# A change to a kernel

A Trainium2 kernel in Tile. Each change is traced through the code before it is run; then its result is given, and at the end why.

## The inputs

From the reference program:

~~~python
D_MODEL = 1024
BATCH = 1
SEQ = 512
DEPTH = 1
D_MIX = D_MODEL
D_REC = D_MIX // 2
D_ATT = D_MIX - D_REC
N_LRU_BLOCKS = 8
LRU_BLOCK = D_REC // N_LRU_BLOCKS
LRU_C = 8.0
CONV_WIDTH = 4
HEAD_DIM = 64
N_HEADS = D_ATT // HEAD_DIM
DILATED_PATTERNS = ((128, 1), (512, 4), (2048, 16))
ROPE_THETA = 10000.0
NORM_EPS = 1e-6
NEG_INF = -1e30
D_IN_PROJ = 2 * D_REC + 4 * D_ATT
SPLIT_IDX = (D_REC, 2 * D_REC, 2 * D_REC + D_ATT, 2 * D_REC + 2 * D_ATT, 2 * D_REC + 3 * D_ATT)
DEPTH_2 = 2
GRID_W = 64
CTX_LEN = 256
Q_BLOCK = 128
EPS = 1e-6
N_MOD = 6
A_HEADS = D_MODEL // 256
A_VDIM = 2 * HEAD_DIM
B_HEADS = D_MODEL // 128
B_KV_HEADS = B_HEADS // 4
B_GROUP = B_HEADS // B_KV_HEADS
A_Q = A_HEADS * 2 * HEAD_DIM
A_K = A_HEADS * 2 * HEAD_DIM
A_V = A_HEADS * A_VDIM
B_Q = B_HEADS * HEAD_DIM
B_K = B_KV_HEADS * HEAD_DIM
B_V = B_KV_HEADS * HEAD_DIM
EVEN_SPLITS = [A_Q, A_Q + A_K, A_Q + A_K + A_V, A_Q + A_K + A_V + B_Q, A_Q + A_K + A_V + B_Q + B_K]
MLA_NOPE = 64
def setup_inputs(seed=0):
    out = dict(first_inputs(seed))
    for name, value in second_inputs(seed + 1).items():
        if name != "x":
            out[name + "_2"] = value
    return out
def setup_inputs(seed=0):
    import zlib
    import numpy as np
    out = dict(_drawn_inputs(seed))
    spreads = {}
    factors = {'conv_b': 4.05,
     'b_rg_a': 8.0,
     'b_rg_x': 8.0,
     'b_ada_2': 4.578,
     'norm_mix_2': 3.808,
     'a_qk_norm_2': 6.244,
     'diff_lambda_2': 4.528,
     'a_subln_2': 2.972,
     'b_qk_norm_2': 8.0,
     'mla_q_norm_2': 8.0,
     'mla_kv_norm_2': 5.1,
     'mla_qk_norm_2': 8.0}
    for name, (base, spread) in spreads.items():
        noise = np.random.default_rng([zlib.crc32(name.encode()), seed]).standard_normal(out[name].shape)
        drawn = base * np.exp(spread * noise) if base else spread * noise
        out[name] = __import__('jax').numpy.asarray(drawn.astype(out[name].dtype))
    for name, factor in factors.items():
        out[name] = (out[name] * factor).astype(out[name].dtype)
    return out
~~~

## The kernel

This version passes the check below. Parts that the changes do not touch are left out, as marked.

~~~python
import math
from functools import partial
import numpy as np
import concourse.bass as bass
from concourse import mybir
F32 = mybir.dt.float32
F32R = mybir.dt.float32r
BF16 = mybir.dt.bfloat16
I32 = mybir.dt.int32
U32 = mybir.dt.uint32
AF = mybir.ActivationFunctionType
OP = mybir.AluOpType
AX = mybir.AxisListType.X
PSUM = bass.MemoryType.PSUM
DRAM = bass.MemoryType.DRAM
D = 1024
S = 512
C = 256
# ... lines 19 to 28 left out
    at, out = 0, {}
# ... lines 30 to 59 left out
def arrange(i):
    col = lambda a: np.asarray(a).reshape(-1, 128).T
    p = {"norm_pre": col(i["norm_pre"]),
# ... lines 63 to 66 left out
         "q_norm": col(i["mla_q_norm_2"]), "kv_norm": col(i["mla_kv_norm_2"]), "c": col(i["c"]),
# ... lines 68 to 70 left out
    a = {"cols": np.concatenate([p[k] for k, _ in COLS], 1),
         "rows": np.concatenate([np.asarray(r[k]).reshape(1, -1) for k, _ in ROWS], 1),
         "pos": np.asarray(i["positions"]).reshape(4, 128).T,
         "x": np.asarray(i["x"])[0], "ctx": np.asarray(i["ctx_2"])[0]}
    a.update(constants())
# ... lines 76 to 83 stand in the diff
        for g, cuts in enumerate(groups):
            p = np.concatenate([w[:, :, c:c + n] for c, n in cuts], 2)
            a[f"{k}_{g}"] = p.transpose(1, 0, 2)
    for k in ("w_ada_2", "b_ada_2", "norm_ffn_2", "w_router_2", "w_exp_gate_2", "w_exp_up_2", "w_exp_down_2"):
        a[k] = np.asarray(i[k])
    return {k: np.ascontiguousarray(v) for k, v in a.items()}
class Pipe:
    def __init__(self, lag=2):
        self.lag, self.units = lag, []
    def emit(self, i):
        for s, back in ((2, self.lag + 1), (0, 0), (1, self.lag)):
            if 0 <= i - back < len(self.units):
                self.units[i - back][s]()
    def push(self, *stages):
        self.units.append(stages)
        self.emit(len(self.units) - 1)
    def flush(self):
        n = len(self.units)
        for i in range(n, n + self.lag + 1):
            self.emit(i)
        self.units = []
def weave(*streams):
    live = [[0.5 / n, 1.0 / n, g] for g, n in streams]
    while live:
        x = min(live, key=lambda z: z[0])
        if next(x[2], True) is None:
            x[0] += x[1]
            yield
        else:
            live.remove(x)
def chain(*gens):
    for g in gens:
        yield from g
def pause(n):
    for _ in range(n):
        yield
def drain(gen):
    while True:
        try:
            next(gen)
        except StopIteration as e:
            return e.value
def take(gen, n):
    for _ in range(n):
        if next(gen, True) is not None:
            return
        yield
class Kernel:
    def __init__(self, tc, ins):
        self.tc, self.nc, self.I = tc, tc.nc, ins
        self.const = self.pool("const")
        self.dram = self.pool("dram", space=DRAM)
        self.small = self.pool("small", 4)
        self.ev = 0
        self.setup()
    def pool(self, name, bufs=1, side="left", space=None):
        kw = {"side": side} if space is None else {"space": space}
        return self.tc.alloc_tile_pool(name=name, bufs=bufs, reuse_waits="pool" if space is DRAM else "tile", **kw)
    def open_psum(self, a, s, width=1024):
        self.psA, self.psS, self.wide = self.pool("psA", a, space=PSUM), self.pool("psS", s, space=PSUM), width
    def close_psum(self):
        self.psS.release()
        self.psA.release()
    def bank(self):
        return self.psA.tile([128, 512], F32, name="bank")
    def bank2(self):
        return self.psS.tile([128, self.wide], F32, name="bank2")
    def st(self, shape, dt=F32, tag="st", bufs=None):
        return self.small.tile(shape, dt, name=tag, tag=f"{tag}_{'x'.join(map(str, shape[1:]))}_{dt}", bufs=bufs)
    def setup(self):
        nc, I = self.nc, self.I
        self.cl, n = offsets(COLS)
        self.cols = self.const.tile([128, n], F32, name="cols")
        nc.sync.dma_start(out=self.cols, in_=I["cols"])
        self.co, n = offsets(CONST)
        self.cons = self.const.tile([128, n], F32, name="cons")
        nc.sync.dma_start(out=self.cons, in_=I["consts"])
# ... lines 161 to 187 left out
        for _ in range(3):
# ... lines 189 to 195 left out
    def evac(self, out, ps, act=2, of=3):
# ... lines 197 to 201 left out
    def open_dense(self, nring, ering, nspl, espl, side="left"):
        self.ring = self.pool("ring", nring, side)
        self.spl = self.pool("split", nspl, side)
        self.ering, self.espl = ering, espl
    def close_dense(self):
        self.spl.release()
        self.ring.release()
    def split(self, hi, lo, w):
        self.nc.scalar.activation(hi, w, AF.Copy)
        self.nc.gpsimd.tensor_sub(lo, w, hi)
    def group(self, src):
        k, n = src.shape[1], src.shape[2]
        out = []
        pr, ps = self.ering // n, self.espl // n
        for a in range(0, k, pr):
            b = min(k, a + pr)
            w = self.ring.tile([128, self.ering], F32, name="w")[:, :(b - a) * n]
            w = w.rearrange("p (k n) -> p k n", n=n)
            self.nc.sync.dma_start(out=w, in_=src[:, a:b, :])
            for c in range(0, b - a, ps):
                d = min(b - a, c + ps)
                hi, lo = (self.spl.tile([128, self.espl], F32R, name=nm)[:, :(d - c) * n]
                          .rearrange("p (k n) -> p k n", n=n) for nm in ("hi", "lo"))
                self.split(hi, lo, w[:, c:d])
                out += [(hi[:, j], lo[:, j]) for j in range(d - c)]
        return out
    def group_(self, src):
# ... lines 229 to 231 left out
        def split():
            w, m = wait.pop(0)
            hi, lo = (self.spl.tile([128, self.espl], F32R, name=nm)[:, :m * n]
                      .rearrange("p (k n) -> p k n", n=n) for nm in ("hi", "lo"))
            self.split(hi, lo, w)
            out.extend((hi[:, j], lo[:, j]) for j in range(m))
        for a in range(0, k, pr):
# ... lines 239 to 241 left out
            wait.append((w, b - a))
# ... lines 243 to 256 left out
    def resident(self, src, pool, ring):
        out = []
        for a in range(0, 8, 2):
            w = ring.tile([128, 2, D], F32, name="wo_raw", bufs=2)
            self.nc.sync.dma_start(out=w, in_=src[:, a:a + 2, :])
            for j in range(2):
                hi, lo = (pool.tile([128, D], F32R, name=f"wo_{nm}{a + j}") for nm in ("hi", "lo"))
                self.split(hi, lo, w[:, j])
                out.append((hi, lo))
        return out
    def mm3(self, ps, lhs, rhs, start, stop):
        t = self.nc.tensor
        t.matmul(ps, lhsT=lhs[0], rhs=rhs[0], start=start, stop=False)
        t.matmul(ps, lhsT=lhs[0], rhs=rhs[1], start=False, stop=False)
        t.matmul(ps, lhsT=lhs[1], rhs=rhs[0], start=False, stop=stop)
    def natural(self, hT, tt, w, c0, n):
        ps = self.bank()[:, :n]
        s = slice(tt * 128, (tt + 1) * 128)
        for k in range(len(w)):
            self.mm3(ps, (hT[0][:, k, s], hT[1][:, k, s]), (w[k][0][:, c0:c0 + n], w[k][1][:, c0:c0 + n]),
                     k == 0, k == len(w) - 1)
        return ps
    def natural_(self, ps, hT, tt, w, c0, n):
        s = slice(tt * 128, (tt + 1) * 128)
        for k in range(len(w)):
            self.mm3(ps, (hT[0][:, k, s], hT[1][:, k, s]), (w[k][0][:, c0:c0 + n], w[k][1][:, c0:c0 + n]),
                     k == 0, k == len(w) - 1)
            if k % 4 == 3 or k == len(w) - 1:
                yield
    def transposed(self, hT, w, c0, n=S):
        ps = self.bank()[:, :n]
# ... lines 288 to 330 left out
        ps = self.bank().rearrange("p (s c) -> p s c", s=4)
# ... lines 332 to 349 left out
    def ada2(self, i, pool, ring, bank):
        nc, I = self.nc, self.I
        mod = self.const.tile([128, 2, 2, 8], F32, name=f"mod2_{i}")
        A = self.const.tile([128, 2, 8], F32, name=f"A2_{i}")
        rowd = self.dram.tile([2, 6 * D], F32, name=f"mrow{i}")
        def done(mods, rows):
            if mods[0]:
                self.ada_store(rows, mods, 2, rowd)
                return
            self.ada_cols(rows, 128, mod, mods, 2)
            for m in range(2):
                nc.vector.scalar_tensor_tensor(A[:, m], mod[:, m, 1, :], 1.0, self.col(f"norm_mix{i}"),
                                               op0=OP.add, op1=OP.mult)
        stat = self.stationary(self.col("c2"), 2, "stat2", pool)
        gen = lambda banks: self.ada(I["w_ada_2"][i], I["b_ada_2"][i], stat, 6, 2, pool, ring, bank, banks, done)
        return (A, mod[:, :, 0, :]), rowd, gen
    def tile_rstd(self, x, pool):
        ssq = self.st([128, 1], tag="ssq")
        junk = pool.tile([128, D], BF16, name="junk", bufs=1)
        self.nc.scalar.activation(junk, x, AF.Square, accum_out=ssq)
# ... lines 370 to 388 left out
    def to_psum(self, nat, t0, t1, w):
        ps = self.bank()[:w, :(t1 - t0) * 128]
        for t in range(t0, t1):
            self.nc.tensor.transpose(ps[:, (t - t0) * 128:(t - t0 + 1) * 128], nat(t), self.ident)
        return ps
    def stack_pair(self, S0, S1, nat, ntt):
        a_, v = self.nc.scalar, self.nc.vector
        for t0 in range(0, ntt, 4):
            t1 = min(ntt, t0 + 4)
            ps = self.to_psum(nat, t0, t1, 128)
            s = slice(t0 * 128, t1 * 128)
            a_.activation(S0[:64, s], ps[:64], AF.Copy)
            a_.activation(S1[64:, s], ps[64:], AF.Copy)
            v.tensor_sub(S0[64:, s], ps[:64], S0[:64, s])
            v.tensor_sub(S1[:64, s], ps[64:], S1[64:, s])
# ... lines 404 to 411 left out
    def dup_pair(self, HL, nat, ntt):
        for t0 in range(0, ntt, 4):
            t1 = min(ntt, t0 + 4)
            ps = self.to_psum(nat, t0, t1, 128)
            for j, (H, L) in enumerate(HL):
                self.dup_head(H, L, ps[64 * j:64 * j + 64], 64 * j, slice(t0 * 128, t1 * 128))
    def dup_one(self, H, L, nat, ntt):
        for t0 in range(0, ntt, 4):
# ... lines 420 to 422 left out
    def stack_keys(self, kh, kl, nat, ntt):
        a_, v = self.nc.scalar, self.nc.vector
        for t0 in range(0, ntt, 4):
            t1 = min(ntt, t0 + 4)
            ps = self.to_psum(nat, t0, t1, 128)
            s = slice(t0 * 128, t1 * 128)
            for j in range(2):
                q, o = slice(64 * j, 64 * j + 64), slice(64 - 64 * j, 128 - 64 * j)
                a_.activation(kh[j][q, s], ps[q], AF.Copy)
                a_.activation(kh[j][o, s], ps[q], AF.Copy)
                v.tensor_sub(kl[q, s], ps[q], kh[j][q, s])
    def scores(self, passes, q0, k0, k1):
        ps = self.bank2()
# ... lines 436 to 444 left out
        nc.vector.tensor_reduce(m, ps, axis=AX, op=OP.max, negate=True)
        p = pool.tile([128, S + C], F32, name="p")[:, :n]
        den = self.st([128, 1], tag="den", bufs=8)
        nc.scalar.activation(p, ps, AF.Exp, bias=m, accum_out=den)
# ... lines 449 to 459 left out
        ps = self.bank()[:, :128]
# ... lines 461 to 469 left out
        def first(b):
            a, _, r = self.softmax(self.scores(passes[b], t * 128, k0, k1), n, pools[0])
            if not by_pe:
                nc.vector.tensor_scalar(a, a, r, None, op0=OP.mult)
            p.append(a)
            rs.append(r)
# ... lines 476 to 509 left out
        for _ in range(3):
# ... lines 511 to 544 left out
            v.tensor_mul(t["acc"], t["acc"], t["s2"])
            v.tensor_scalar(t["acc"], t["acc"], 1.0 / k, None, op0=OP.add)
        v.tensor_mul(t["acc"], t["acc"], t["s"])
        v.tensor_scalar(t["m"], lam, -1.0, 0.0, op0=OP.mult, op1=OP.max)
        sp = pool.tile([128, n], F32, name="softplus")
        v.scalar_tensor_tensor(sp, t["acc"], 2.0, t["m"], op0=OP.mult, op1=OP.add)
        return sp
    def first(self, xd):
        nc, I = self.nc, self.I
# ... lines 554 to 556 left out
        held = lambda: psM.tile([128, 512], F32, name="held")
        ap = self.pool("ada")
        aring = self.pool("aring", 2)
        keep = self.pool("f_keep", side="right")
        Y = keep.tile([128, 8, S], F32, name="Y")
# ... lines 562 to 577 left out
        hT = (hi, lo)
# ... lines 579 to 584 left out
        ada1 = lambda banks, ring: self.ada(I["w_ada"], I["b_ada"], stat, 3, 1, ap, ring, held, banks, done1)
        w = drain(self.group_(I["w_in_0"]))
        mods = ada1((0,), sring)
        drain(take(mods, 4))
# ... lines 589 to 611 left out
        drain(mods)
# ... lines 613 to 618 left out
        sc = self.pool("f_sc", side="right")
        stk = self.pool("f_stk", 2, side="right")
        pp = self.pool("f_p", 4, side="right")
        pt = self.pool("f_pT", 3, side="right")
        pipe = Pipe()
        def silu2(dst, ps):
            th = sc.tile([128, S], F32, name="th", bufs=1)
            nc.scalar.activation(th, ps, AF.Tanh, scale=0.5)
            v.scalar_tensor_tensor(dst, th, 1.0, ps, op0=OP.add, op1=OP.mult)
        def put_y(part, j, y):
            g = self.col(("norm_rec", "norm_att")[part])[:, j:j + 1]
            sq = sc.tile([128, S], F32, name="th", bufs=1)
            nc.scalar.activation(sq, y, AF.Square)
            nc.scalar.activation(Y[:, 4 * part + j], y, AF.Copy, scale=g)
            yield
            ps = self.bank()[:, :8].rearrange("p (t c) -> p t c", t=4)
            for t in range(4):
                nc.tensor.matmul(ps[:, t, :], lhsT=sq[:, t * 128:(t + 1) * 128], rhs=ones, start=True, stop=True)
            v.tensor_copy(ssy[:, part, :, j], ps[:, :, 0])
        def lru(e, w):
            ps = self.bank()
            yield from self.transposed_(ps, hT, w, 0)
            xpad = sc.tile([128, S + 3], F32, name="xpad", bufs=1)
            v.memset(xpad[:, :3], 0.0)
            nc.scalar.activation(xpad[:, 3:], ps, AF.Copy)
            cw = lambda k: self.col("conv_w")[:, 4 * e + k:4 * e + k + 1]
            y = sc.tile([128, S], F32, name="xc", bufs=1)
            v.tensor_scalar(y, xpad[:, 0:S], cw(0), self.col("conv_b")[:, e:e + 1], op0=OP.mult, op1=OP.add)
            for k in range(1, 4):
                v.scalar_tensor_tensor(y, xpad[:, k:k + S], cw(k), y, op0=OP.mult, op1=OP.add)
            yield
            ps = self.bank()
            yield from self.transposed_(ps, hT, w, 128)
            sga = sc.tile([128, S], F32, name="sga", bufs=1)
            silu2(sga, ps)
            yield
            th = []
            for j in range(2):
                ps = self.bank()
                nc.tensor.matmul(ps, lhsT=wbd[:, j, e, :], rhs=y, start=True, stop=True)
                th.append(sc.tile([128, S], F32, name=f"gate{j}", bufs=1))
# ... lines 660 to 678 left out
            yield from put_y(0, e, a)
            yield
        def project(j, w):
            qk = sc.tile([128, 4, 256], F32, name="qk", bufs=1)
            vt = sc.tile([128, 4, 128], F32, name="vt", bufs=2)
            for t in range(4):
                ps = self.bank()[:, :384]
                yield from self.natural_(ps, hT, t, w, 0, 384)
                raw = sc.tile([128, 4, 2, 32], F32, name="raw", bufs=2)
                nc.scalar.activation(raw, ps[:, :256].rearrange("p (h s i) -> p h s i", s=2, i=32), AF.Copy)
                nc.scalar.activation(vt[:, t], ps[:, 256:], AF.Copy)
                t1 = sc.tile([128, 4, 2, 32], F32, name="t1", bufs=1)
                o = qk[:, t].rearrange("p (h s i) -> p h s i", s=2, i=32)
                for a in range(2):
                    h = slice(2 * a, 2 * a + 2)
                    nc.gpsimd.tensor_mul(t1[:, h], raw[:, h], cs[:, a, t, None].to_broadcast([128, 2, 2, 32]))
                    for s in range(2):
                        v.tensor_mul(o[:, h, s, :], raw[:, h, 1 - s, :],
                                     sn[:, a, t, None, s, :].to_broadcast([128, 2, 32]))
                nc.gpsimd.tensor_add(o, o, t1)
            ps = self.bank()
            yield from self.transposed_(ps, hT, w, 384)
            sgb = sc.tile([128, S], F32, name="sgb", bufs=2)
            silu2(sgb, ps)
            yield
            qs = [stk.tile([128, S], F32R, name="qs") for _ in range(2)]
            ks = [stk.tile([128, S], F32R, name="kh") for _ in range(2)]
            kl = stk.tile([128, S], F32R, name="kl", bufs=1)
            self.stack_pair(qs[0], qs[1], lambda t: qk[:, t, 0:128], 4)
            yield
            self.stack_keys(ks, kl, lambda t: qk[:, t, 128:256], 4)
            yield
            return vt, sgb, qs, ks, kl
        def attend(j, vt, sgb, qs, ks, kl):
            y = sc.tile([128, S], F32, name="yb", bufs=1)
            for t in range(4):
                n = (t + 1) * 128
                pT, ps_ = [], []
                def first(b, t=t, n=n, ps_=ps_):
                    ps = self.bank2()
                    nn = max(n, 256)
                    sl = slice(64 * b, 64 * b + 64)
# ... lines 721 to 733 left out
                def second(b, n=n, ps_=ps_, pT=pT):
                    pT.append(pt.tile([128, 4, 128], F32, name="pT"))
                    self.transpose_keys(ps_[b], n, pT[b])
                def third(t=t, n=n, pT=pT):
                    ps = self.pv(pT, lambda i, b: vt[:, i, 64 * b:64 * b + 64], 0, t + 1)
                    v.scalar_tensor_tensor(y[:, t * 128:n], ps, 0.5, sgb[:, t * 128:n], op0=OP.mult, op1=OP.mult)
                    if t == 3:
                        drain(put_y(1, j, y))
                pipe.push(partial(first, 0), partial(second, 0), lambda: None)
                yield
                pipe.push(partial(first, 1), partial(second, 1), third)
                yield
        cur = {}
        def get(key, src):
            cur[key] = yield from self.group_(src)
        def dense(j):
            if j >= 0:
                main = lru(j, cur["l"])
                if j + 1 < 4:
                    main = weave((main, 13), (get("p", I[f"w_in_{j + 1}"]), 8))
                yield from main
            if j + 1 < 4:
                def pr():
# ... lines 757 to 767 stand in the diff
            p.release()
        self.close_dense()
        aring.release()
        ap.release()
        hp = self.pool("e_h")
        h2 = [hp.tile([128, 8, S + C], F32R, name=n) for n in ("h_hi", "h_lo")]
        wp = self.pool("f_wo")
        wr = self.pool("f_wr")
        wo = self.resident(I["w_out_0"], wp, wr)
        mp = self.pool("f_mix", side="right")
# ... lines 778 to 780 left out
        self.bcast_row(npost, I["norm_post"], D)
# ... lines 782 to 794 left out
        for t in range(4):
# ... lines 796 to 814 left out
            nc.gpsimd.dma_start(out=xd[t * 128:(t + 1) * 128, :], in_=mix)
            xn = mp.tile([128, D], F32, name="xn", bufs=2)
            nc.scalar.activation(xn, mix, AF.Copy)
            xs.append(xn)
        hidden(xs, 2, 0)
        mp.release()
        wr.release()
        wp.release()
        keep.release()
        psM.release()
        self.close_psum()
# ... lines 826 to 832 stand in the diff
    def rope2_tables(self, pool, gain, w, scale, name):
        v = self.nc.vector
        g = pool.tile([128, w], F32, name=f"g_{name}")
# ... lines 836 to 838 left out
        v.tensor_mul(ct, self.grid[:, 0], g[:, None, :].to_broadcast([128, 4, w]))
# ... lines 840 to 847 left out
    def rope2(self, x, tabs, t, pool):
# ... lines 849 to 855 left out
        t1, t2 = (pool.tile([128, 512], F32, name=n, bufs=1)[:, :nt * nh * w]
# ... lines 857 to 869 left out
        self.nc.vector.tensor_reduce(ss, sq, axis=AX, op=OP.add)
    def even(self, hp, hT, w):
        nc, I = self.nc, self.I
        v = nc.vector
        late = lambda: None
        keep = self.pool("e_keep", side="right")
        Y = keep.tile([128, 8, S + C], F32, name="Y")
# ... lines 877 to 887 left out
        tq = self.pool("e_tab", side="right")
# ... lines 889 to 894 left out
        sc = self.pool("e_sc", side="right")
        stk = self.pool("e_stk", 4, side="right")
        pp = self.pool("e_p", 4, side="right")
        pt = self.pool("e_pT", 3, side="right")
        order = (4, 5, 0, 1, 2, 3)
        pipe = Pipe()
        def project(g, w):
# ... lines 902 to 905 left out
            ss = sc.tile([128, 6, 5], F32, name="ss", bufs=2)
            if nh < 5:
                nc.gpsimd.memset(ss[:, :, nh:], 1.0)
            for t in order:
                if t == 2 and g == 0:
                    late()
                ps = self.bank()[:, :384]
                yield from self.natural_(ps, hT, t, w, 0, 384)
                nc.scalar.activation(x[:, t], ps[:, :64 * nh], AF.Copy)
                nc.scalar.activation(vt[:, t], ps[:, 64 * nh:], AF.Copy)
                self.head_ssq(ss[:, t, :nh], x[:, t].rearrange("p (h w) -> p h w", w=64), 64, sc)
            r = self.rsqrt(ss.rearrange("p t h -> p (t h)"), 30, 1.0 / 64).rearrange("p (t h) -> p t h", t=6)
            xh = x.rearrange("p t (h w) -> p t h w", w=64)
            yield
            for t0 in (4, 0, 2):
                xt = xh[:, t0:t0 + 2]
                nc.gpsimd.tensor_mul(xt, xt, r[:, t0:t0 + 2, :nh, None].to_broadcast([128, 2, nh, 64]))
                t1 = t0 if t0 < 4 else None
                self.rope2(xt[:, :, :nq], tab[0 if g < 2 else 1][0], t1, sc)
                self.rope2(xt[:, :, nq:], tab[0 if g < 2 else 1][1], t1, sc)
                yield
            return x, vt
        def tiles(tag, n):
            return [stk.tile([128, S + C], F32R, name=tag, bufs=6 if tag == "ks" else 4) for _ in range(n)]
# ... lines 930 to 936 left out
        def attend_a(h, vt, kh, kl, qs):
            oa = sc.tile([128, 6, 128], F32, name="oa", bufs=1)
            so = sc.tile([128, 6], F32, name="so", bufs=2)
            for t in order:
# ... lines 941 to 943 left out
                def first(c, t=t, k0=k0, n=n, p=p, dens=dens, rs=rs):
                    sl = slice(64 * c, 64 * c + 64)
                    a, den, r = self.softmax(self.scores([(qs[c], kh[c]), (qs[c][sl], kl[sl])], t * 128, k0, S + C),
                                             n, pp)
                    p.append(a)
                    dens.append(den)
                    rs.append(r)
                    if c == 1:
                        f = self.st([128, 1], tag="ratio")
                        v.scalar_tensor_tensor(f, dens[0], nlam, rs[1], op0=OP.mult, op1=OP.mult)
                        v.scalar_tensor_tensor(p[0], p[1], f, p[0], op0=OP.mult, op1=OP.add)
                def second(n=n, p=p, wT=wT):
                    wT.append(pt.tile([128, 6, 128], F32, name="pT"))
                    self.transpose_keys(p[0], n, wT[0])
                def third(t=t, k0=k0, n=n, rs=rs, wT=wT):
# ... lines 959 to 963 left out
                    junk = sc.tile([128, 128], BF16, name="junk", bufs=1)
# ... lines 965 to 979 left out
        def stacks_b(x, pair):
            if pair == 0:
                kh, kl = tiles("ks", 2)
                self.dup_one(kh, kl, lambda t: x[:, t, 256:320], 6)
                stacks_b.k = kh, kl
            qs = tiles("qs", 2)
# ... lines 986 to 988 left out
            kh, (kl,), qs = tiles("ks", 2), tiles("ks", 1), tiles("qs", 2)
# ... lines 990 to 992 left out
        cur = {"w": w}
        def prepare(g):
            x, cur["vt"] = yield from project(g, cur["w"])
            if g + 1 < 6:
                cur["w"] = yield from self.group_(I[f"w_in_even_2_{g + 1}"])
            if g < 2:
                cur["st"] = stacks_b(x, 0)
                yield
                cur["x"] = x
            else:
                cur["st"] = stacks_a(x)
                yield
# ... lines 1005 to 1007 left out
        drain(prepare(0))
        for g in range(6):
            vt, st = cur["vt"], cur["st"]
            nxt = prepare(g + 1) if g + 1 < 6 else iter(())
            if g < 2:
                drain(second_pair())
# ... lines 1014 to 1017 left out
            drain(weave((main, 12), (nxt, 28)))
# ... lines 1019 to 1030 left out
    def out_and_route(self, i, keep, Y, wsrc, load_x, rowd, acc, order):
        nc, I = self.nc, self.I
# ... lines 1033 to 1035 left out
        H = self.dram.tile([nt * 128, D], F32, name=f"H{i}")
        rp = self.route
        op = self.pool(f"op{i}", side="right")
        AB = op.tile([128, nv, 3, D], F32, name="ffn_ab")
# ... lines 1040 to 1048 left out
        hT = op.tile([128, 8, nt * 128], F32, name="ffn_hT")
# ... lines 1050 to 1085 left out
        for t0, t1, q0 in ((4, nt, 32), (0, 4, 0)):
# ... lines 1087 to 1116 left out
        for r in range(8):
            a = affs[r % 2]
            sl = slice(8 * r, 8 * r + 8)
# ... lines 1120 to 1125 left out
        ps = self.bank().rearrange("p (a c) -> p a c", a=4)
# ... lines 1127 to 1132 left out
        R = {"H": H, "gx": gx, "sx": sx, "gt": gt, "acc": acc, "nv": nv}
# ... lines 1134 to 1140 left out
        m5 = R["m5"] = rp.tile([128, 512], F32, name="m5")
        for h in range(2):
            self.bcast_row(m5[64 * h:64 * h + 64], rowd[0:1, 5 * D + 512 * h:], 512)
        if nv == 2:
            cx, ct = R["cx"], R["ct"] = rp.tile([64, 16], I32, name="cx"), rp.tile([64, 16], F32, name="ct")
            v.tensor_copy(cx[:32], ps[:32, 0, 32:48])
            v.tensor_scalar(cx[32:], ps[:32, 0, 32:48], float(C), None, op0=OP.add)
            mc = R["mc5"] = rp.tile([64, 512], F32, name="mc5")
            for h in range(2):
                v.tensor_copy(ct[32 * h:32 * h + 32], ps[:32, 1, 32:48])
                self.bcast_row(mc[32 * h:32 * h + 32], rowd[1:2, 5 * D + 512 * h:], 512)
        rt.release()
# ... lines 1153 to 1162 stand in the diff
            t = ring.tile([128, 4, D], F32, name="we")
            nc.sync.dma_start(out=t, in_=w.rearrange("(k p) n -> p k n", p=128)[:, k0:k0 + 4, :])
            return t
        def prep(e):
            X = wk.tile([n, D], F32, name="X")
            nc.gpsimd.indirect_dma_start(out=X, out_offset=None, in_=R["H"],
                                         in_offset=bass.IndirectOffsetOnAxis(ap=R["gx"][:, e:e + 1], axis=0))
            ps = self.bank2().rearrange("p (k c) -> p k c", c=128)
# ... lines 1171 to 1176 left out
        for e in range(EXPERTS):
# ... lines 1178 to 1199 left out
                sc = wk.tile([64, 512], F32, name="sc")
# ... lines 1201 to 1210 left out
            hT = wk.tile([128, 4, w_], F32, name="hT")
# ... lines 1212 to 1214 left out
            for j in range(4):
# ... lines 1216 to 1220 left out
                if pz is not None:
                    for kh in range(2):
                        for h in range(2):
                            q = 64 * kh + 32 * h
                            nc.tensor.matmul(pz[q:q + 32], lhsT=hT[:, j, 128 + 32 * kh:160 + 32 * kh],
                                             rhs=wd[kh][:, j, 512 * h:512 * h + 512], start=j == 0, stop=j == 3)
            yl = wk.tile([128, 512], F32, name="yl")
            v.scalar_tensor_tensor(yl, py, R["gt"][:, e:e + 1], R["m5"], op0=OP.mult, op1=OP.mult)
            nc.gpsimd.indirect_dma_start(out=R["acc"][0], in_=yl, in_offset=None, compute_op=OP.add,
                                         out_offset=bass.IndirectOffsetOnAxis(ap=R["sx"][:, e:e + 1], axis=0))
            if pz is not None:
                yc = wk.tile([64, 512], F32, name="yc")
                nc.scalar.activation(yc, pz[64:], AF.Copy)
                v.tensor_add(yc, yc, pz[:64])
                v.scalar_tensor_tensor(yc, yc, R["ct"][:, e:e + 1], R["mc5"], op0=OP.mult, op1=OP.mult)
                nc.gpsimd.indirect_dma_start(out=R["acc"][1], in_=yc, in_offset=None, compute_op=OP.add,
# ... lines 1237 to 1245 stand in the diff
        Y = keep.tile([128, 8, S], F32, name="Y")
        sm = self.pool("o_small", side="right")
        tg = self.pool("o_grid", side="right")
# ... lines 1249 to 1251 left out
        tq = self.rope2_tables(sm, mk[:, 64:96], 32, sc_, "oq")
        tk = self.rope2_tables(sm, mk[:, 160:192], 32, 1.0, "ok")
        tg.release()
        gq = sm.tile([128, 64], F32, name="gq")
        v.scalar_tensor_tensor(gq, mk[:, :64], sc_, mk[:, 96:160], op0=OP.mult, op1=OP.mult)
# ... lines 1257 to 1263 stand in the diff
        hT = (hi, lo)
        A, B = AB
        hb = self.pool("o_hb", side="right")
        for t0, m in ((4, 1), (0, 0), (2, 0)):
            xs = []
            for t in (t0, t0 + 1):
                x = hb.tile([128, D], F32, name="x", bufs=4)
                self.load_acc(x, *((acc[0], S, t) if t < 4 else (acc[1], C, t - 4)))
                xs.append(x)
            self.build_hT(xs, A[:, m], B[:, m], hi, lo, t0 * 128, hb)
# ... lines 1274 to 1323 stand in the diff
                self.head_ssq(ss[:, t, 1], qr[:, t], 32, sc)
# ... lines 1325 to 1379 stand in the diff
        I, nc = self.I, self.nc
        self.load_rows()
# ... lines 1382 to 1404 stand in the diff
            p.release()
INPUTS = (["cols", "rows", "consts", "mask", "grid64", "grid32", "pos", "x", "ctx", "w_ada", "b_ada", "norm_post",
# ... lines 1407 to 1413 stand in the diff
    from concourse.bass_utils import run_bass_kernel_spmd
    nc = bacc.Bacc("TRN2", target_bir_lowering=False, num_devices=1)
    a = arrange(inputs)
    arrays = {f"in_{k}_dram": a[k] for k in INPUTS}
    ins = {k: nc.dram_tensor(f"in_{k}_dram", a[k].shape, mybir.dt.from_np(a[k].dtype), kind="ExternalInput").ap()
# ... lines 1419 to 1425 left out
~~~

## The check

Each version is built for the chip and then run in the instruction-level simulator with its race detector on. The run must end, and the outputs must be finite and agree with the reference within bounds. A version can fail by a data race, a semaphore race, a deadlock, NaN or inf, wrong values, a read of memory that it has not written, or a refusal by the build. The simulator fills memory that was never written with NaN and refuses most reads of bytes that still belong to an earlier tile. Tile gives a tile its slot at its first write; tiles of one tag take their slots in the order in which the code first writes them, while other ready work may be reordered; a deadlock over slots is found when the kernel is built.

## Change 1, to the kernel above

~~~diff
--- before.py
+++ after.py
@@ -76,8 +76,7 @@
     for k in ("w_ada", "b_ada", "norm_post", "w_rg_a", "w_rg_x"):
         a[k] = np.asarray(i[k])[0]
     for k, groups in (("w_in", FIRST_GROUPS), ("w_in_even_2", EVEN_GROUPS), ("w_in_odd_2", [[(0, 416)]]),
-                      ("w_q_up_2", [[(384 * g, 384)] for g in range(4)]),
-                      ("w_kv_up_2", [[(256 * g, 256)] for g in range(8)]),
+                      ("w_q_up_2", [[(0, 1536)]]), ("w_kv_up_2", [[(0, 2048)]]),
                       ("w_out", [[(0, D)]]), ("w_out_even_2", [[(0, D)]]), ("w_out_odd_2", [[(0, D)]])):
         w = np.asarray(i[k])[0]
         w = w.reshape(-1, 128, w.shape[1])
@@ -757,11 +756,12 @@
                     cur["a"] = yield from project(j + 1, cur["p"])
                 yield from weave((pr(), 13), (get("l", I[f"w_in_{5 + j}"]), 4))
         AB, rowd, gen2 = self.ada2(0, ap, aring, held)
-        adas = chain(gen2((0,)), ada1((1,), aring), gen2((1, 2)))
+        AB3, rowd3, gen3 = self.ada2(1, ap, aring, held)
+        adas = chain(gen2((0,)), ada1((1,), aring), gen2((1, 2)), gen3((0, 1, 2)))
         cur["p"] = w
-        drain(weave((dense(-1), 17), (take(adas, 10), 9)))
+        drain(weave((dense(-1), 17), (take(adas, 14), 14)))
         for j in range(4):
-            drain(weave((attend(j, *cur["a"]), 8), (dense(j), (38, 38, 38, 13)[j]), (take(adas, 10), 9)))
+            drain(weave((attend(j, *cur["a"]), 8), (dense(j), (38, 38, 38, 13)[j]), (take(adas, 14), 14)))
         drain(adas)
         pipe.flush()
         for p in (pt, pp, stk, sc, k2, proj):
@@ -826,7 +826,7 @@
         self.open_psum(4, 2)
         self.open_dense(2, 768, 4, 768)
         w = drain(self.group_(I["w_in_even_2_0"]))
-        return rowd, (hp, h2, w)
+        return rowd, rowd3, AB3, (hp, h2, w)
     def load_grid(self, w, pool):
         self.grid = pool.tile([128, 2, 4, w], F32, name=f"grid{w}")
         self.nc.gpsimd.dma_start(out=self.grid, in_=self.I[f"grid{w}"].rearrange("p (a t w) -> p a t w", a=2, t=4))
@@ -1153,10 +1153,12 @@
         op.release()
         keep.release()
         return R
-    def experts(self, i, R, nring):
+    def experts(self, i, R, nring, ahead=None):
         nc, I = self.nc, self.I
         v = nc.vector
         n = 96 if R["nv"] == 2 else 64
+        after = ahead() if ahead else iter(())
+        next(after, None)
         wk = self.pool(f"moe{i}", 2, side="right")
         ring = self.pool(f"mring{i}", nring)
         def load(w, k0):
@@ -1237,9 +1239,15 @@
                                              out_offset=bass.IndirectOffsetOnAxis(ap=R["cx"][:, e:e + 1], axis=0))
             if e + 1 < EXPERTS:
                 XT = XTn
+            if e == 10:
+                got = drain(after)
         ring.release()
         wk.release()
-    def odd(self, acc, AB):
+        return got
+    def odd_weights(self):
+        self.open_dense(2, 1024, 4, 832)
+        return (yield from self.group_(self.I["w_in_odd_2_0"]))
+    def odd(self, acc, AB, w):
         nc, I = self.nc, self.I
         v = nc.vector
         keep = self.pool("o_keep", side="right")
@@ -1257,7 +1265,8 @@
         cq = [sm.tile([128, 2, S], F32R, name=f"cq{i}") for i in range(2)]
         ckv = [sm.tile([128, 1, S + C], F32R, name=f"ckv{i}") for i in range(2)]
         krs = sm.tile([128, S + C], F32R, name="krs")
-        self.open_dense(2, 1664, 5, 832)
+        wq = [sm.tile([128, 2, 1536], F32R, name=f"wq{i}") for i in range(2)]
+        wkv = [sm.tile([128, 1, 2048], F32R, name=f"wkv{i}") for i in range(2)]
         hp = self.pool("o_h")
         hi = hp.tile([128, 8, S + C], F32R, name="h_hi")
         lo = hp.tile([128, 8, S + C], F32R, name="h_lo")
@@ -1274,50 +1283,65 @@
         hb.release()
         pj = self.pool("o_p", side="right")
         raw = pj.tile([128, 6, 416], F32, name="raw6")
-        w = self.group(I["w_in_odd_2_0"])
         cut = ((0, 256, 4), (256, 384, 6), (384, 416, 6))
         ss = [pj.tile([128, 6], F32, name=f"oss{j}") for j in range(3)]
-        for t in (4, 5, 0, 1, 2, 3):
-            ps = self.natural(hT, t, w, 0, 416)
-            nc.scalar.activation(raw[:, t], ps, AF.Copy)
-            for j, (a, b, n) in enumerate(cut):
-                if t < n:
-                    junk = pj.tile([128, 256], BF16, name="junk", bufs=1)
-                    nc.scalar.activation(junk[:, :b - a], ps[:, a:b], AF.Square, accum_out=ss[j][:, t:t + 1])
+        def resident(dst, src):
+            n = src.shape[2]
+            step = n // 2 if n < 2048 else 1024
+            for k in range(src.shape[1]):
+                for c in range(0, n, step):
+                    r = self.ring.tile([128, self.ering], F32, name="w")[:, :step]
+                    nc.sync.dma_start(out=r, in_=src[:, k, c:c + step])
+                    yield
+                    self.split(dst[0][:, k, c:c + step], dst[1][:, k, c:c + step], r)
+        def down():
+            for t in (4, 5, 0, 1, 2, 3):
+                ps = self.bank()[:, :416]
+                yield from self.natural_(ps, hT, t, w, 0, 416)
+                nc.scalar.activation(raw[:, t], ps, AF.Copy)
+                for j, (a, b, n) in enumerate(cut):
+                    if t < n:
+                        junk = pj.tile([128, 256], BF16, name="junk", bufs=1)
+                        nc.scalar.activation(junk[:, :b - a], ps[:, a:b], AF.Square, accum_out=ss[j][:, t:t + 1])
+        drain(weave((down(), 12), (chain(resident(wkv, I["w_kv_up_2_0"]), resident(wq, I["w_q_up_2_0"])), 6)))
         r = [self.rsqrt(ss[j][:, :n], n, 1.0 / (b - a)) for j, (a, b, n) in enumerate(cut)]
-        for t in range(6):
-            for j, (a, b, n) in enumerate(cut):
-                if t < n:
-                    v.tensor_scalar(raw[:, t, a:b], raw[:, t, a:b], r[j][:, t:t + 1], None, op0=OP.mult)
-        for dst, c0, j, t0, t1, g in ((cq, 0, 0, 0, 4, "q_norm"), (cq, 128, 1, 0, 4, "q_norm"),
-                                      (ckv, 256, 0, 0, 4, "kv_norm"), (ckv, 256, 0, 4, 6, "kv_norm")):
+        for j, (a, b, n) in enumerate(cut):
+            v.tensor_mul(raw[:, :n, a:b], raw[:, :n, a:b], r[j][:, :, None].to_broadcast([128, n, b - a]))
+        for dst, c0, j, t0, t1, g in ((ckv, 256, 0, 4, 6, "kv_norm"), (ckv, 256, 0, 0, 4, "kv_norm"),
+                                      (cq, 0, 0, 0, 4, "q_norm"), (cq, 128, 1, 0, 4, "q_norm")):
             ps = self.to_psum(lambda t: raw[:, t, c0:c0 + 128], t0, t1, 128)
             s = slice(t0 * 128, t1 * 128)
             gc = self.col(g)[:, j:j + 1]
             nc.scalar.activation(dst[0][:, j, s], ps, AF.Copy, scale=gc)
             v.scalar_tensor_tensor(dst[1][:, j, s], ps, gc, dst[0][:, j, s], op0=OP.mult, op1=OP.subtract)
-        for t in (0, 2, 4):
-            self.rope2(raw[:, t:t + 2, 384:].rearrange("p t (h w) -> p t h w", h=1), tk, t if t < 4 else None, pj)
-        kd = pj.tile([128, 6, 4, 32], F32, name="kr4")
-        nc.gpsimd.tensor_copy(kd, raw[:, :, None, 384:].to_broadcast([128, 6, 4, 32]))
-        for t0, t1 in ((0, 4), (4, 6)):
-            ps = self.to_psum(lambda t: kd[:, t].rearrange("p a i -> p (a i)"), t0, t1, 128)
-            s = slice(t0 * 128, t1 * 128)
-            nc.scalar.activation(krs[:, s], ps, AF.Copy)
-            v.tensor_sub(krs[64:, s], ps[64:], krs[64:, s])
-        pj.release()
+        def rope_keys():
+            for t in (0, 2, 4):
+                self.rope2(raw[:, t:t + 2, 384:].rearrange("p t (h w) -> p t h w", h=1), tk, t if t < 4 else None, pj)
+            kd = pj.tile([128, 6, 4, 32], F32, name="kr4")
+            nc.gpsimd.tensor_copy(kd, raw[:, :, None, 384:].to_broadcast([128, 6, 4, 32]))
+            yield
+            for t0, t1 in ((0, 4), (4, 6)):
+                ps = self.to_psum(lambda t: kd[:, t].rearrange("p a i -> p (a i)"), t0, t1, 128)
+                s = slice(t0 * 128, t1 * 128)
+                nc.scalar.activation(krs[:, s], ps, AF.Copy)
+                v.tensor_sub(krs[64:, s], ps[64:], krs[64:, s])
         hp.release()
-        sc = self.pool("o_sc", side="right")
-        stk = self.pool("o_stk", 3, side="right")
-        pp = self.pool("o_pp", 5, side="right")
-        pt = self.pool("o_pT", 4, side="right")
+        self.close_dense()
+        sc = self.pool("o_sc")
+        stk = self.pool("o_stk", 2)
+        pp = self.pool("o_pp", 4)
+        pt = self.pool("o_pT", 4)
+        pipe = Pipe()
+        cur = {}
         def project_q(g):
-            w = self.group(I[f"w_q_up_2_{g}"])
             qn = sc.tile([128, 4, 4, 64], F32, name="qn", bufs=2)
             qr = sc.tile([128, 4, 4, 32], F32, name="qr", bufs=2)
             ss = sc.tile([128, 4, 2, 4], F32, name="qss", bufs=2)
+            w = [(wq[0][:, k], wq[1][:, k]) for k in range(2)]
             for t in range(4):
-                ps = self.natural(cq, t, w, 0, 384).rearrange("p (h w) -> p h w", w=96)
+                ps = self.bank()[:, :384]
+                yield from self.natural_(ps, cq, t, w, 384 * g, 384)
+                ps = ps.rearrange("p (h w) -> p h w", w=96)
                 nc.scalar.activation(qn[:, t], ps[:, :, :64], AF.Copy)
                 nc.scalar.activation(qr[:, t], ps[:, :, 64:], AF.Copy)
                 self.head_ssq(ss[:, t, 0], qn[:, t], 64, sc)
@@ -1325,55 +1349,77 @@
             v.tensor_scalar(ss[:, :, 1], ss[:, :, 1], 2.0, None, op0=OP.mult)
             r = self.rsqrt(ss.rearrange("p t a h -> p (t a h)"), 32, 1.0 / 64)
             r = r.rearrange("p (t a h) -> p t a h", a=2, h=4)
-            for t in range(4):
-                v.tensor_mul(qn[:, t], qn[:, t], r[:, t, 0, :, None].to_broadcast([128, 4, 64]))
-                nc.gpsimd.tensor_mul(qn[:, t], qn[:, t], gq[:, None, :].to_broadcast([128, 4, 64]))
-                v.tensor_mul(qr[:, t], qr[:, t], r[:, t, 1, :, None].to_broadcast([128, 4, 32]))
+            yield
             for t in (0, 2):
-                self.rope2(qr[:, t:t + 2], tq, t, sc)
-            return qn, qr
+                s = slice(t, t + 2)
+                v.tensor_mul(qr[:, s], qr[:, s], r[:, s, 1, :, None].to_broadcast([128, 2, 4, 32]))
+                self.rope2(qr[:, s], tq, t, sc)
+                nc.gpsimd.tensor_mul(qn[:, s], qn[:, s], r[:, s, 0, :, None].to_broadcast([128, 2, 4, 64]))
+                nc.gpsimd.tensor_mul(qn[:, s], qn[:, s], gq[:, None, None, :].to_broadcast([128, 2, 4, 64]))
+                yield
+            cur["q"] = qn, qr
         def project_kv(pair):
-            w = self.group(I[f"w_kv_up_2_{pair}"])
             kn = sc.tile([128, 6, 2, 64], F32, name="kn", bufs=2)
             vn = sc.tile([128, 6, 2, 64], F32, name="vn", bufs=2)
             ss = sc.tile([128, 6, 2], F32, name="kss", bufs=2)
+            w = [(wkv[0][:, 0], wkv[1][:, 0])]
             for t in range(6):
-                ps = self.natural(ckv, t, w, 0, 256).rearrange("p (h w) -> p h w", w=128)
+                ps = self.bank()[:, :256]
+                yield from self.natural_(ps, ckv, t, w, 256 * pair, 256)
+                ps = ps.rearrange("p (h w) -> p h w", w=128)
                 nc.scalar.activation(kn[:, t], ps[:, :, :64], AF.Copy)
                 nc.scalar.activation(vn[:, t], ps[:, :, 64:], AF.Copy)
                 self.head_ssq(ss[:, t], kn[:, t], 64, sc)
             r = self.rsqrt(ss.rearrange("p t h -> p (t h)"), 12, 1.0 / 64).rearrange("p (t h) -> p t h", t=6)
-            v.tensor_mul(kn, kn, r[:, :, :, None].to_broadcast([128, 6, 2, 64]))
-            return kn, vn
-        def attend(pair, qn, qr, kn, vn):
+            yield
+            for t in (0, 2, 4):
+                nc.gpsimd.tensor_mul(kn[:, t:t + 2], kn[:, t:t + 2],
+                                     r[:, t:t + 2, :, None].to_broadcast([128, 2, 2, 64]))
+            yield
+            cur["kv"] = kn, vn
+        def stacks(pair):
             g = 2 * (pair % 2)
-            qs = [[stk.tile([128, S], F32R, name=n) for n in ("qh", "ql")] for _ in range(2)]
-            ks = [stk.tile([128, S + C], F32R, name="ks") for _ in range(2)]
-            qp = [stk.tile([128, S], F32R, name="qp") for _ in range(2)]
-            self.dup_pair(qs, lambda t: qn[:, t, g:g + 2].rearrange("p h w -> p (h w)"), 4)
-            self.stack_pair(ks[0], ks[1], lambda t: kn[:, t].rearrange("p h w -> p (h w)"), 6)
+            qn, qr = cur["q"]
+            kn, vn = cur["kv"]
+            qh = [stk.tile([128, S], F32R, name=f"qh{b}") for b in range(2)]
+            ql = stk.tile([128, S], F32R, name="ql")
+            ks = [stk.tile([128, S + C], F32R, name=f"ks{b}") for b in range(2)]
+            qp = [stk.tile([128, S], F32R, name=f"qp{b}") for b in range(2)]
+            self.stack_keys(qh, ql, lambda t: qn[:, t, g:g + 2].rearrange("p h w -> p (h w)"), 4)
+            yield
             ps = self.to_psum(lambda t: qr[:, t, g:g + 2].rearrange("p h w -> p (h w)"), 0, 4, 64)
             for b in range(2):
                 for o in (0, 64):
                     nc.scalar.activation(qp[b][o:o + 32], ps[32 * b:32 * b + 32], AF.Copy)
                     v.tensor_sub(qp[b][o + 32:o + 64], ps[32 * b:32 * b + 32], qp[b][o:o + 32])
-            passes = [((qs[b][0], ks[b]), (qs[b][1], ks[b]), (qp[b], krs)) for b in range(2)]
+            yield
+            self.stack_pair(ks[0], ks[1], lambda t: kn[:, t].rearrange("p h w -> p (h w)"), 6)
+            yield
+            passes = []
+            for b in range(2):
+                sl = slice(64 * b, 64 * b + 64)
+                passes.append(((qh[b], ks[b]), (ql[sl], ks[b][sl]), (qp[b], krs)))
+            cur["a"] = passes, vn
+        def attend(pair, passes, vn):
             for t in range(4):
                 self.att_pair(pipe, passes, t, 0, S + C, lambda i, b: vn[:, i, b],
                               Y[:, pair, t * 128:(t + 1) * 128], (pp, pt), True)
-        pipe = Pipe()
-        q = project_q(0)
-        kv = project_kv(0)
+                yield
+        def prepare(pair):
+            if pair % 2 == 0:
+                yield from project_q(pair // 2)
+            yield from project_kv(pair)
+            yield from stacks(pair)
+        drain(chain(project_kv(0), rope_keys(), project_q(0), stacks(0)))
         for pair in range(8):
-            attend(pair, *q, *kv)
             if pair + 1 < 8:
-                if pair % 2:
-                    q = project_q((pair + 1) // 2)
-                kv = project_kv(pair + 1)
+                drain(weave((attend(pair, *cur["a"]), 4), (prepare(pair + 1), 12 if pair % 2 == 0 else 20)))
+            else:
+                drain(attend(pair, *cur["a"]))
         pipe.flush()
         for p in (pt, pp, stk, sc):
             p.release()
-        self.close_dense()
+        pj.release()
         sm.release()
         return keep, Y
     def main(self, out):
@@ -1382,23 +1428,17 @@
         xd = self.dram.tile([S, D], F32, name="x1d")
         acc = (self.dram.tile([2 * S, 512], F32, name="xacc"), self.dram.tile([2 * C, 512], F32, name="cacc"))
         self.route = self.pool("route")
-        rowd, state = self.first(xd)
+        rowd, rowd2, AB, state = self.first(xd)
         keep, Y = self.even(*state)
         def load_x(x, t):
             src, r = (xd, t) if t < 4 else (I["ctx"], t - 4)
             nc.sync.dma_start(out=x, in_=src[r * 128:(r + 1) * 128, :])
         self.open_psum(4, 2)
         R = self.out_and_route(0, keep, Y, I["w_out_even_2_0"], load_x, rowd, acc, (4, 5, 0, 1, 2, 3))
-        ap = self.pool("ada_")
-        ring = self.pool("aring_", 8)
-        AB, rowd, gen = self.ada2(1, ap, ring, self.bank2)
-        drain(gen((0, 1, 2)))
-        ring.release()
-        ap.release()
-        self.experts(0, R, 6)
-        keep, Y = self.odd(acc, AB)
+        w = self.experts(0, R, 6, self.odd_weights)
+        keep, Y = self.odd(acc, AB, w)
         R = self.out_and_route(1, keep, Y, I["w_out_odd_2_0"], lambda x, t: self.load_acc(x, acc[0], S, t),
-                               rowd, (out, None), (0, 1, 2, 3))
+                               rowd2, (out, None), (0, 1, 2, 3))
         self.experts(1, R, 8)
         self.close_psum()
         for p in (self.route, self.small, self.dram, self.const):
@@ -1407,7 +1447,7 @@
            "w_rg_a", "w_rg_x", "w_ada_2", "b_ada_2", "norm_ffn_2", "w_router_2", "w_exp_gate_2", "w_exp_up_2",
            "w_exp_down_2", "w_in_odd_2_0", "w_out_0", "w_out_even_2_0", "w_out_odd_2_0"]
           + [f"w_in_{g}" for g in range(8)] + [f"w_in_even_2_{g}" for g in range(6)]
-          + [f"w_q_up_2_{g}" for g in range(4)] + [f"w_kv_up_2_{g}" for g in range(8)])
+          + ["w_q_up_2_0", "w_kv_up_2_0"])
 def kernel(**inputs):
     import concourse.bacc as bacc
     import concourse.tile as tile
~~~

### Trace

1. Inventory, in diff order.
- `arrange`: `w_q_up_2` and `w_kv_up_2` each become one group, of widths 1536 and 2048.
- `first`: `ada2(1, ...)` joins `ada2(0, ...)` in pool `ap`; `gen3` is appended to `adas`, and 14 replaces 10 in `take`. The return gains `rowd3, AB3`.
- `experts`: `ahead` opens `ring` and `split` before `wk` and `mring`; it is drained at `e == 10`.
- `odd`: `wq` and `wkv` stand in `sm`. `down`, `resident` and `rope_keys` are generators. `o_sc`, `o_stk` (2), `o_pp` (4) and `o_pT` (4) go left. Projections, `stacks` and `attend` are woven.
- `main` and `INPUTS`: the middle ada block is removed and the names follow.

2. Input shapes. `w.reshape(-1, 128, n)` then `transpose(1, 0, 2)` gives [128,2,1536] and [128,1,2048], under the names `w_q_up_2_0` and `w_kv_up_2_0`. `INPUTS` lists both. These match `wq` and `wkv`.

3. `ada2` twice in `ap`. Both calls run `self.stationary(self.col("c2"), 2, "stat2", pool)`, and `ap` has one buffer. If the tag is the name, the second stat2 waits until the matmuls of `gen2` have read the first. `gen3` comes after `gen2` in `chain`, and nothing in `gen2` needs the second tile, so no cycle appears in the printed lines. The body of `stationary` is left out. The names `mod2_1`, `A2_1` and `mrow1` differ from those of i=0.

4. `experts` without `ahead`. `after = iter(())`, and `drain` returns `None` from StopIteration. Is `got` always bound? `ct` is [64,16] and is indexed by `e`, so 16 experts reach `e == 10`.

5. `odd_weights`. With n=416, `pr = 832 // 416 = 2`, so four chunks of 832 columns need four hi and four lo tiles; `split` has 4 of each. `return (yield from ...)` hands the list to `drain`. The left stack is ring, split, mring. `mring` goes first, then `hp` opens and closes, then `close_dense`, so the stack order holds.

6. `resident`. The steps are 1024 for kv and 768 for q, both within `ering` = 1024. It makes six pieces, each loaded, yielded and then split. All of `wq` and `wkv` is written: kv at 0 and 1024, q at 0 and 768 for each k. All of it is traced before the first projection.

7. Norms. `raw[:, :n, a:b]` is scaled by `r[j]` broadcast over b-a; rows 4 and 5 of columns 0:256 stay unscaled, and `cq` reads only t 0..4. `rope_keys` reads `raw` in `pj`, which now lives to the end. The right stack is keep, sm, pj, and the releases are `pj` then `sm`.

8. `stacks`. `stack_keys(qh, ql, ...)` puts q_hi of head j on both halves and q_lo in `ql` rows 64j to 64j+64. `stack_pair` puts k_hi of head 0 in rows 0 to 63 and its lo in 64 to 127, mirrored for head 1. The passes `(qh[b], ks[b])` and `(ql[sl], ks[b][sl])` give hi·hi + hi·lo + lo·hi. The values are right.

9. Space. In `odd` before hb closes, among others: Y 16384, cq 8192, ckv 6144, krs 3072, wq 24576, wkv 16384, h 49152, ring 8192, split 26624 and x 16384, together 175104 bytes of about 208 KiB. The sizes of const, small and route are left out, so the total cannot be formed.

10. Do slots of `vn` survive the weave? `vn = sc.tile(..., bufs=2)`. vn(0) and vn(2) share slot A; vn(1) and vn(3) share slot B. `Pipe()` has lag 2, so the third stage of unit i is emitted at push i+3. The pushes of `att_pair` are left out; the printed sibling in `first` makes two per tile, with `third` on the second. On that form the last tile of pair 1 is units U-2 and U-1, and the third of U-1, which reads vn(1), is emitted at push U+2. That is the t=1 step of `attend(2, ...)`. With one push per tile it would come later still.

11. Trip pair=1. `weave((attend, 4), (prepare(2), 20))`: `project_q(1)` takes seven yields (4+1+2), so `project_kv(2)` starts near 0.025 + 7·0.05 = 0.375. Its first write of vn(2) is at 0.425, after the second attend step at 0.375. The readers of vn(0) are already traced, so this trip closes.

12. Trip pair=2. `weave((attend, 4), (prepare(3), 12))`: attend steps stand at 0.125, 0.375, 0.625 and 0.875. Prepare steps stand at 0.042, 0.125, 0.208, 0.292 and 0.375. `wkv` has one k, so `natural_` yields once per tile.
- 0.042: bank for kv t0, matmuls.
- 0.125: `vn[:, 0]` copy traced, bank for t1; attend t=0 also traced (seconds of U-2 and U-1, third of U-3).
- 0.208: copy of t1, bank for t2.
- 0.292: copy of t2, bank for t3.
- 0.375: attend t=1, whose first push emits the third of U-1.

13. Can the copies run? The first write of vn(3) needs slot B, held by vn(1) until the pv of unit U-1 has read it. So the banks of t0 to t3 cannot be freed: each waits for `nc.scalar.activation(vn[:, t], ps[:, :, 64:], AF.Copy)`. `kn` is not the obstacle, since kn(1) was last read in `stacks(1)`.

14. Where does that pv get its output? From psA, as `ps = self.bank()[:, :128]` indicates. `main` calls `self.open_psum(4, 2)`, so tag "bank" has four slots, and its tiles are first written in code order. Banks t0 to t3 precede the pv bank and take all four. The pv then waits for bank t0, t0 waits for vn(3), and vn(3) waits for the pv. Reordering other ready work does not help, because the fifth bank cannot overtake t3.

15. Does a float tie rescue it? At 0.375 the order of attend and prepare matters only for t4; t0 to t3 are traced before in either case. In the old code `attend(pair)` was traced whole before `project_kv(pair + 1)`, so the late thirds always preceded the write.

16. Other rings. `p` is read by its second two pushes later and `pT` one or two pushes after that, so four of each fit if each stage takes one. `qh`, `ql`, `ks` and `qp` are read in the first stage, which has no lag; two slots suffice.

17. Weighing. Shapes, names and score algebra hold. The cycle between two `vn` slots and four psA banks at pair 2 follows from the weights 4 and 12 and from the lag, given at most two pushes per tile. The second risk is the shared stat2 tile, with the unformed space total behind it. The build is expected to report a deadlock over slots.

Verdict before the run: it deadlocks (chance of passing: 32 in 100).

### Result

The version deadlocked.

~~~text
DeadlockException: Deadlock detected!
Tile vn_13409 (needed by I-13485, InstActivation from kernel.py::1371) is waiting for a slot of tag 'vn' (without tag= or offset=, a tile's tag is its name) of pool 'o_sc' (bufs=2); all of that tag's slots are held by vn_12551, vn_13073.
Tile bank_13516 (needed by I-13517, InstMatmult from kernel.py::268) is waiting for a slot of tag 'bank' (without tag= or offset=, a tile's tag is its name) of pool 'psA' (bufs=4); all of that tag's slots are held by bank_13411, bank_13489, bank_13498, bank_13507.
Tile bank2_13747 (needed by I-13748, InstMatmult from kernel.py::438) is waiting for a slot of tag 'bank2' (without tag= or offset=, a tile's tag is its name) of pool 'psS' (bufs=2); all of that tag's slots are held by bank2_13644, bank2_13669.
Tile p_13653 (needed by I-13655, InstActivation from kernel.py::447) is waiting for a slot of tag 'p' (without tag= or offset=, a tile's tag is its name) of pool 'o_pp' (bufs=4); all of that tag's slots are held by p_13443, p_13468, p_13548, p_13573.
If the tiles on a line above must be live at the same time, raise bufs= for their tag or give some of them another tag.
  line 1461, in kernel: with tile.TileContext(nc) as tc:
~~~

## Trying a fix

Steps 12 to 14 found this cycle. vn_13409 is vn(3), held out by vn_12551 and vn_13073; bank_13411, 13489, 13498 and 13507 are t0 to t3. bank_13516 is t4's, traced before the late pv. A third `vn` slot is needed.

~~~diff
--- before.py
+++ after.py
@@ -1361,5 +1361,5 @@
         def project_kv(pair):
             kn = sc.tile([128, 6, 2, 64], F32, name="kn", bufs=2)
-            vn = sc.tile([128, 6, 2, 64], F32, name="vn", bufs=2)
+            vn = sc.tile([128, 6, 2, 64], F32, name="vn", bufs=3)
             ss = sc.tile([128, 6, 2], F32, name="kss", bufs=2)
             w = [(wkv[0][:, 0], wkv[1][:, 0])]
~~~

With three slots vn(3) takes that of vn(0), whose last reader is traced during pair 1. The copies of t0 to t3 then run, free their banks, and the late pv follows. The same holds for every later pair. The third slot adds 3072 bytes per partition; with the left-out pools the total cannot be formed, so space is the main risk. A hidden race or wrong value is a smaller one. Chance of passing: 84 in 100.

The patched version passed the check.

The run confirms that a third `vn` slot breaks the cycle, that the larger `o_sc` fits, and that no second fault shows in the check; the patched version was not run on a chip. The patch cures the fault for the check. It adds no order and keeps the change, the `weave` weights and all psA banks. It gives up 3072 bytes per partition. A third slot is not the only possible cure: a later start of `prepare` in the `weave` could also put the lagged reader before the write of vn(3), but that was not tried. The pushes of `att_pair` rest on left-out lines.

## Why change 1 failed

The slot rule stated with the check decides it: tiles of one tag are first written in code order, so a pv traced after projections takes its bank after theirs. Those projections waited for the very slot that this pv reads. Before the change, `attend(pair)` was traced whole before `project_kv(pair + 1)`, so the lagged readers always stood in front of the write that needed their slot.

On a chip. The build stops while the instructions are being ordered, so no program exists and nothing reaches a chip.

On a chip. The build stops while the instructions are being ordered, so no program exists and nothing reaches a chip.

The trace in hindsight. Steps 10 to 14 decided it and found the real cycle. False: step 14 has "the fifth bank cannot overtake t3" with the pv's bank as the fifth. The message's waiting bank is needed by a matmul of `mm3`, so it is t4's, and the pv's comes after it. Step 15 left that tie open; the id order shows that `prepare` went first at 0.375. Step 10 rested on the left-out pushes of `att_pair`; the id order agrees with it. Steps 3 and 9 left open the shared stat2 slot and the space total. The patched version touches neither stat2 nor any pool but `o_sc`, which it enlarges, and it passed, so neither was a fault. The items listed in step 9 add up to 175104.

To carry over. When a generator that fills a small ring is woven with a lagged pipeline, find the trace position of the last reader of the old slot. Then check whether tiles of any other tag which that reader also needs, here a PSUM tag, are first written before it and wait for the same ring.
